# A change to a kernel

A Trainium2 kernel in raw Bass. Each change is traced through the code before it is run; then its result is given, and at the end why.

## The inputs

From the reference program:

~~~python
D_MODEL = 1024
BATCH = 1
SEQ = 512
DEPTH = 1
HEAD_DIM = 128
HEADS_PER_GROUP = 4
ATTN_GROUPS = ((128, 1), (512, 4), (2048, 16))
N_ATTN_GROUPS = len(ATTN_GROUPS)
ATTN_HEADS = HEADS_PER_GROUP * N_ATTN_GROUPS
ATTN_QK_WIDTH = ATTN_HEADS * HEAD_DIM
ATTN_OUT_WIDTH = HEADS_PER_GROUP * HEAD_DIM
BLOCK = 128
ROPE_THETA = 500000.0
ROPE_DIM = HEAD_DIM // 4
SSM_WIDTH = 512
SSM_GROUP = 16
SSM_GROUPS = SSM_WIDTH // SSM_GROUP
SSM_STATE = 64
DT_MIN = 0.001
DT_MAX = 0.1
D_FF = -(-8 * D_MODEL // (3 * 256)) * 256
PLE_DIM = 256
EPS = 1e-6
IN_WIDTH = 3 * ATTN_QK_WIDTH + SSM_WIDTH + 2 * D_MODEL
D_RNN = 1280
RNN_BLOCK = 64
N_RNN_BLOCKS = D_RNN // RNN_BLOCK
CONV_WIDTH = 4
LRU_C = 8.0
N_HEADS_MLA = 16
QK_NOPE = 64
QK_ROPE = 32
V_HEAD = 64
Q_LORA = 384
KV_LORA = 256
ROPE_THETA_2 = 10000.0
Q_BLOCK = 128
D_FF_2 = 2816
FFN_CONV = 3
D_IN = D_RNN + Q_LORA + KV_LORA + QK_ROPE + 2 * D_MODEL
_drawn_inputs = setup_inputs
def setup_inputs(seed=0):
    out = dict(first_inputs(seed))
    for name, value in second_inputs(seed + 1).items():
        if name != "x":
            out[name + "_2"] = value
    return out
def setup_inputs(seed=0):
    import zlib
    import numpy as np
    out = dict(_drawn_inputs(seed))
    spreads = {}
    factors = {'g_mix': 4.196,
     'a_re': 64.0,
     'a_im': 3.316,
     'log_dt': 3.399,
     'b_re': 4.681,
     'b_im': 4.644,
     'c_re': 4.599,
     'c_im': 4.662,
     'b_ada_2': 3.9,
     'norm1_g_2': 8.0,
     'conv_b_2': 7.179,
     'b_gate_a_2': 64.0,
     'b_gate_x_2': 59.294,
     'q_norm_g_2': 8.0,
     'w_uq_2': 2.888,
     'kv_norm_g_2': 8.0,
     'norm2_g_2': 8.0,
     'ffn_conv_b_2': 34.467,
     'final_g_2': 7.57}
    for name, (base, spread) in spreads.items():
        noise = np.random.default_rng([zlib.crc32(name.encode()), seed]).standard_normal(out[name].shape)
        drawn = base * np.exp(spread * noise) if base else spread * noise
        out[name] = __import__('jax').numpy.asarray(drawn.astype(out[name].dtype))
    for name, factor in factors.items():
        out[name] = (out[name] * factor).astype(out[name].dtype)
    return out
~~~

## The kernel

This version passes the check below. Parts that the changes do not touch are left out, as marked.

~~~python
import math
from contextlib import ExitStack
import numpy as np
import concourse.bass as bass
from concourse import mybir
F32 = mybir.dt.float32
F32R = mybir.dt.float32r
BF16 = mybir.dt.bfloat16
I32 = mybir.dt.int32
ALU = mybir.AluOpType
ACT = mybir.ActivationFunctionType
AX = mybir.AxisListType.X
ADD, SUB, MUL, MAX, MIN = ALU.add, ALU.subtract, ALU.mult, ALU.max, ALU.min
T = 512
CB = 8
W = CB * 128
NRAW, NHL = 4, 3
# ... lines 18 to 25 left out
SMALL = [("g_mix", 8), ("g_ffn", 8), ("g_final", 8), ("n1", 8), ("n2", 8), ("gf2", 8), ("b_ada", 48),
         ("convw", 40), ("convb", 10), ("ba", 10), ("bx", 10), ("lru", 10), ("qg", 3), ("kg", 2),
# ... lines 28 to 33 left out
    _o += _w
NSMALL = _o
HALF, S_N1, S_N2, S_GF = 94, 32, 40, 48
ST_M, ST_D, ST_1, ST_2, ST_R1, ST_R12, ST_V2, ST_K, ST_Q, ST_N3, ST_F, ST_SP, ST_MM, ST_MD = (
# ... lines 38 to 51 stand in the diff
        "turned": "bTp vtr ptr0 ptr1 rows otr"}.items():
    for _kind in _kinds.split():
        SHARED[_kind] = _sem
class Counts:
# ... lines 56 to 63 left out
    def sig(self, kind, *key, by=1):
        name = SHARED.get(kind, kind)
        n = self.total.get(name, 0) + by
        self.total[name] = n
        if (kind,) + key in self.value:
            raise ValueError(f"{kind} {key} twice")
        self.value[(kind,) + key] = n
        return self.sem(kind), by
    def at(self, kind, *key):
        if self.known is None:
            return self.sem(kind), 1
        return self.sem(kind), self.known[(kind,) + key]
# ... lines 76 to 84 left out
XG, RBS = [(22, 23), (24, 25), (26, 27), (28, 29), (67, 68), (69, 70), (71, 72), (73, 74)], 66
N1 = [(2 * k, 2 * k + 1) for k in range(8)]
# ... lines 87 to 93 left out
QT, KT, VT, VN, PT_, PR = (51, 54), (52, 55), (53, 56), (57, 58), (61, 62), (59, 60)
# ... lines 95 to 99 left out
GATE = [57, 53, 77, 55, 56, 76, 59, 60, 61, 62, 58, 79, 51, 52, 75, 54]
SIG, NORMED = (43, 44), (42, 43, 44)
HS = range(34, 42)
# ... lines 103 to 105 left out
SILU = (73, 74, 75)
CR, WADA, PART, POS2 = 20, (22, 24, 26), 28, 29
RC2, RS2, RST, KEEP = 76, 77, 78, 79
NN = [(51 + 2 * k, 52 + 2 * k) for k in range(8)]
XC, XR, XX = range(0, 10), range(10, 20), range(20, 30)
# ... lines 111 to 113 left out
QL, KL = [(49, 50), (30, 31), (72, 73)], [(32, 33), (47, 48)]
KR = 74
GRNN = HS
VS = [[42, 43, 44, 45], [46, 67, 68, 69]]
GMLA = range(0, 8)
YM = [(8 + j, 16 + j) for j in range(8)]
# ... lines 120 to 125 stand in the diff
DIL = (1, 4, 16)
SCALE = 1.0 / math.sqrt(128.0)
SC2 = 1.0 / math.sqrt(96.0)
SHUF = list(range(16, 32)) + list(range(16))
# ... lines 130 to 133 left out
def program(nc, blocks, wst, xT, pT, small, consts, pos1, pos2, cT, wadaT, bcmp, ccmp, gblk, spare, spare2, us, ys, out):
    ctx = ExitStack()
    with ctx:
        def sb(name, shape, dt=F32):
            return ctx.enter_context(nc.sbuf_tensor(name, shape, dt))
        raw = sb("raw", [128, NRAW * W])
# ... lines 140 to 142 left out
        ident = sb("ident", [128, 128])
        ones = sb("ones", [128, 128])
        maskb = sb("maskb", [128, 3 * 128], BF16)
        identb = sb("identb", [128, 128], BF16)
        mod = sb("mod", [128, 48])
        scl = sb("scl", [128, 96])
        stat = sb("stat", [128, 240])
# ... lines 150 to 157 left out
        B = [ctx.enter_context(nc.psum_tensor(f"bank{i}", [128, 512], F32))[:, :] for i in range(8)]
        counts = Counts(nc, ctx)
        sig, at = counts.sig, counts.at
        def now(kind):
            return counts.sem(kind), counts.total[kind]
        def F(i, n=1):
            return tf[i] if n == 1 else wide[i]
        def R(i):
            return tr[i]
# ... lines 167 to 170 left out
        first, done = {}, {}
        def made(name, m):
            return at("blk", done[name, m])
# ... lines 174 to 183 left out
        def tensor(e):
# ... lines 185 to 200 left out
            def proj(name, m, bank, ops, ks=None, k0=0, need=None):
                for k in range(len(ops)) if ks is None else ks:
                    if need:
                        e.wait_ge(*at("oplo", need, k))
                    hi, lo = ops[k]
                    blk(name, k0 + k, m, bank, R(hi), R(lo), k == 0, k == len(ops) - 1)
            def proj2(a, ma, ba, b, mb, bb, ops, need, k0=0):
                for k in range(len(ops)):
                    proj(a, ma, ba, ops, [k], k0, need)
                    proj(b, mb, bb, ops, [k], k0)
            def total(name, acc, bank, last=7):
                e.wait_ge(*at("acc", name, last))
                for j in range(4):
                    ins = e.matmul(bank[:, j:j + 1], F(acc)[:, j * 128:(j + 1) * 128], ones[:, 0:1], start=True, stop=True,
                                   skip_group_check=True)
                ins.then_inc(*sig("tot", name))
            def total2(name, acc, bank):
                e.wait_ge(*at("acc", name, 6))
                for j in range(4):
                    e.matmul(bank[:, j:j + 1], F(acc)[:, j * 128:(j + 1) * 128], ones[:, 0:1], start=j == 0, stop=False,
                             skip_group_check=True)
            def total3(name, tmp, bank):
                e.wait_ge(*at("sq", name, 7))
                for j in range(4):
                    ins = e.matmul(bank[:, j:j + 1], F(tmp)[:, j * 128:(j + 1) * 128], ones[:, 0:1], start=False, stop=True,
                                   skip_group_check=True)
                ins.then_inc(*sig("tot", name))
            def busy(bank, n):
                for _ in range(n):
                    e.matmul(bank[:, 128:256], ones[:, :], ones[:, :], start=True, stop=True)
            def spread(name, dg, bank):
                e.wait_ge(*at("dg", name))
                e.matmul(bank, ones[:, :], F(dg), start=True, stop=True).then_inc(*sig("rb", name))
# ... lines 234 to 274 left out
            def values(b):
                g = b % 3
                e.wait_ge(*at("pt1" if g == 0 else "pt0", b))
                vn, p0, p1 = F(VN[b % 2]), F(PT_[0]), F(PT_[1])
# ... lines 279 to 402 left out
            def bank(*freed_by):
                e.wait_ge(*at(*freed[-4]))
                freed.append(freed_by)
                return B[(len(freed) - 5) % 4]
            ba, bb = bank("ap", 0), bank("ap", 1)
# ... lines 408 to 413 left out
            ba, bb = bank("h_out", 0), bank("h_out", 1)
# ... lines 415 to 423 left out
            for hf in range(2):
                for m in range(11 * hf, 11 * hf + 11):
                    ba, bb = bank("silu", m), bank("fu_ev", m)
                    if m == 0:
                        proj2("fg", m, ba, "fu", m, bb, N1, "n2")
                    else:
                        proj("fg", m, ba, N1)
                        proj("fu", m, bb, N1)
                for k in range(11):
                    if k == 0:
                        ba, bb = bank("h_fd", hf, 0), bank("h_fd", hf, 1)
                    e.wait_ge(*at("oplo", "fa", 11 * hf + k))
                    proj("fd", (hf, 0), ba, ACTS, [k], 11 * hf)
# ... lines 437 to 455 stand in the diff
                    e.wait_ge(*at("gw", 4))
                else:
                    e.wait_ge(*at("lru_i", i - 1))
                for c in range(2):
                    for x in range(2):
                        of, to = slice(64 * x, 64 * x + 64), slice(64 * (x ^ c), 64 * (x ^ c) + 64)
# ... lines 462 to 470 stand in the diff
                    b_ = bank("krsh")
# ... lines 472 to 479 stand in the diff
                if m == 18:
                    spread("nk", 75, B[6])
                if m == 19:
                    e.wait_ge(*at("x2", 7))
                    spread("nq", 71, B[7])
            for hf in range(2):
                bs = []
                for k in range(2):
# ... lines 488 to 495 left out
                    if hf == 0:
                        e.wait_ge(*at("oplo", "kl", k))
                    hi, lo = KL[k]
# ... lines 499 to 506 left out
            ba, bb = bank("pr_ev", 0), bank("pr_ev", 1)
# ... lines 508 to 546 left out
            def mscore(h, n):
                bk, w = B[3 + (n + 1) % 2], (n + 1) * 128
# ... lines 549 to 562 left out
                e.matmul(bk[:, 0:w], F(QM[h % 2])[K, n * 128:(n + 1) * 128], F(KM[h % 2])[K, 0:w], start=True, stop=True,
                         skip_group_check=True)
                e.matmul(bk[:, n * 128:w], identb[:, :], maskb[:, m_diag:m_diag + 128], start=False, stop=True,
                         skip_group_check=True).then_inc(*sig("msc", h, n))
            def mturn(h, kb):
                bk = B[5 + kb % 2]
# ... lines 569 to 687 left out
            ba, bb = bank2(0, "h_o2", 0), bank2(1, "h_o2", 1)
# ... lines 689 to 698 left out
            for hf in range(2):
                for m in range(11 * hf, 11 * hf + 11):
                    ba, bb = bank2(p, "cv_g", m), bank2(p + 1, "cv_u", m)
# ... lines 702 to 707 left out
                ba, bb = bank2(p, "h_dn", hf, 0), bank2(p + 1, "h_dn", hf, 1)
# ... lines 709 to 734 left out
        def scalar(e):
            ready = [0]
            def prep(b):
                for c in range(ready[0], min(b // CB + 3, NCHUNK)):
                    e.wait_ge(*at("w%d" % (c % NRAW), c))
                    if c >= NHL:
                        e.wait_ge(*at("blk", CB * (c - NHL + 1) - 1))
                    e.activation(whi[:, c % NHL * W:(c % NHL + 1) * W], raw[:, c % NRAW * W:(c % NRAW + 1) * W],
                                 ACT.Copy).then_inc(*sig("hi", c))
                    ready[0] = c + 1
            def start_of(name, m):
                prep(first.get((name, m), 0))
            def square(name, k, src, acc, tmp, scale=1.0):
                if k > 2:
                    e.wait_ge(*at("acc", name, k - 2))
                e.activation(F(acc if k == 0 else tmp[k % 2]), src, ACT.Square, scale=scale).then_inc(*sig("sq", name, k))
# ... lines 751 to 781 left out
            def u_raw(j):
# ... lines 783 to 794 left out
            def exps(b, part):
# ... lines 796 to 802 left out
                for n, o, w in parts:
                    c = ST_D + g * 16 + n * 4 + h
                    ins = e.activation(F(PR[part])[:, o:o + w], B[2 + part][:, o:o + w], ACT.Exp, scale=SCALE,
                                       bias=scl[:, 4 * (b % 2) + n:4 * (b % 2) + n + 1], accum_out=stat[:, c:c + 1])
# ... lines 807 to 829 left out
            def ssm_direct(j):
                e.wait_ge(*at("direct", j))
                t, b7 = (x.rearrange("p (k c) -> p k c", k=4) for x in (F(TT), B[7]))
                for r in range(4):
                    rs, o = slice(32 * r, 32 * r + 32), 32 * (3 - r)
# ... lines 835 to 977 left out
            for hf in range(2):
                for m in range(11 * hf, 11 * hf + 11):
                    if m:
                        start_of("fg", m)
                    if m % 11:
                        e.wait_ge(*at("fu_ev", m - 1))
                        e.activation(R(ACTS[(m - 1) % 11][0]), F(SILU[(m - 1) % 3]), ACT.Copy).then_inc(*sig("ophi", "fa", m - 1))
                    if m == 1:
                        e.wait_ge(*at("lru_a"))
                        e.activation(stat[:, ST_SP + 10:ST_SP + 20], stat[:, ST_SP:ST_SP + 10], ACT.Exp).then_inc(*sig("lru_z"))
                        e.wait_ge(*at("cT"))
                        e.activation(F(CR, 2), F(CR, 2), ACT.Silu).then_inc(*sig("cr"))
                    if m:
                        start_of("fu", m)
                    e.wait_ge(*made("fg", m))
                    if m >= 3:
                        e.wait_ge(*at("oplo", "fa", m - 3))
                    e.activation(F(SILU[m % 3]), B[p % 4], ACT.Silu).then_inc(*sig("silu", m))
# ... lines 996 to 999 left out
                e.activation(R(ACTS[10][0]), F(SILU[m % 3]), ACT.Copy).then_inc(*sig("ophi", "fa", m))
                prep(first.get(("fd", (hf, 0)), 0) + 16)
                p += 8
# ... lines 1003 to 1016 stand in the diff
                if m:
                    sums(m - 1)
                e.wait_ge(*made("pg", m))
                e.activation(F(SILU[m % 2]), B[m % 4], ACT.Sigmoid).then_inc(*sig("pg_s", m))
# ... lines 1021 to 1031 stand in the diff
                e.wait_ge(*at("lru_g", i, 1))
                for x in range(2):
                    to, of = slice(64 * x, 64 * x + 64), slice(64 - 64 * x, 128 - 64 * x)
                    ins = e.activation(F(XX[i])[to, :], B[5][of, :], ACT.Sigmoid, bias=col("bx", i)[to, :])
                ins.then_inc(*sig("lru_i", i))
            def lru_tanh(i):
                e.wait_ge(*at("lru_ix", i))
                e.activation(F(XC[i]), F(XR[i]), ACT.Tanh, scale=stat[:, ST_SP + 50 + i:ST_SP + 51 + i]).then_inc(*sig("lru_t", i))
            def lru_exp(i):
                e.wait_ge(*at("lru_m", i))
                e.activation(F(XR[i]), F(XR[i]), ACT.Exp, scale=stat[:, ST_SP + 60 + i:ST_SP + 61 + i]).then_inc(*sig("lru_e", i))
            def lru_sqrt(i):
                e.activation(F(XC[i]), F(XC[i]), ACT.Sqrt).then_inc(*sig("lru_q", i))
            def lru_hi(i):
                e.wait_ge(*at("lru_h", i))
                e.activation(R(YR[i][0]), F(XC[i]), ACT.Copy).then_inc(*sig("ophi", "yr", i))
# ... lines 1048 to 1202 left out
            for m in range(8):
                if m >= 2:
                    start_of("pm", m)
                e.wait_ge(*at("gmla", m))
                e.activation(F(GMLA[m]), F(GMLA[m]), ACT.Sigmoid).then_inc(*sig("gmla_s", m))
                if m:
                    e.wait_ge(*at("mg2", m - 1))
                    e.activation(R(NN[m - 1][0]), F(GMLA[m - 1]), ACT.Copy).then_inc(*sig("ophi", "mg2", m - 1))
            prep(first.get(("out2", 0), 0))
            e.wait_ge(*at("mg2", 7))
            e.activation(R(NN[7][0]), F(GMLA[7]), ACT.Copy).then_inc(*sig("ophi", "mg2", 7))
            prep(first.get(("out2", 0), 0) + 8)
            for m in range(8):
                if m >= 2:
                    start_of("out2", m)
                e.wait_ge(*at("h_o2", m))
                square("n3", m, F(HS[m]), 24, (25, 26))
            prep(first.get(("up", 0), 0))
# ... lines 1221 to 1227 stand in the diff
                    if m:
                        start_of("up", m)
                    if m % 11:
                        e.wait_ge(*at("ua", m - 1))
                        e.activation(R(ACTS2[(m - 1) % 11][0]), F(CG[(m - 1) % 3]), ACT.Copy).then_inc(*sig("ophi", "ua", m - 1))
                    e.wait_ge(*made("up", m))
                    if m >= 3:
                        e.wait_ge(*at("oplo", "ua", m - 3))
                    e.activation(F(CG[m % 3]), B[p % 4], ACT.Identity, bias=col("fcb", m), scale=col("fcw", 88 + m)).then_inc(
# ... lines 1237 to 1241 left out
                    e.wait_ge(*made("up", 22 + m))
                    e.activation(F(CU[m % 3]), B[(p + 1) % 4], ACT.Identity, bias=col("fcb", 22 + m),
                                 scale=col("fcw", 110 + m)).then_inc(*sig("cv1", m))
# ... lines 1245 to 1267 left out
        def vector(e):
            ready = [0]
            def prep(b):
                for c in range(ready[0], min(b // CB + 3, NCHUNK)):
                    ready[0] = c + 1
                    if not on_pool(c):
                        h = c % NHL * W
                        e.wait_ge(*at("hi", c))
                        e.tensor_tensor(wlo[:, h:h + W], raw[:, c % NRAW * W:(c % NRAW + 1) * W], whi[:, h:h + W].bitcast(F32),
                                        SUB).then_inc(*sig("lov", c))
            def start_of(name, m):
                prep(first.get((name, m), 0))
            def then(ins):
                ins.then_inc(*sig("dve", counts.total.get("dve", 0)))
                e.wait_ge(*now("dve"))
            def add_up(name, k, acc, tmp):
                e.wait_ge(*at("sq", name, k))
                if k > 1:
                    e.wait_ge(*at("acc", name, k - 1))
                e.tensor_tensor(F(acc), F(acc), F(tmp[k % 2]), ADD).then_inc(*sig("acc", name, k))
            def variance(name, bank, width, so):
                e.wait_ge(*at("tot", name))
# ... lines 1290 to 1297 stand in the diff
            def scaled(name, n, src, g, rb, w, ops, ahead=()):
                e.wait_ge(*at("rb", name))
                for k in range(n + 1):
                    if 3 <= k < n:
                        e.wait_ge(*at("oplo", name, k - 3))
                    if k < n:
                        e.scalar_tensor_tensor(out=F(w[k % len(w)]), in0=F(src[k]), scalar=g(k), in1=rb, op0=MUL,
                                               op1=MUL).then_inc(*sig("w", name, k))
                    if k:
# ... lines 1307 to 1314 stand in the diff
                        e.scalar_tensor_tensor(out=F(w[k % 3]), in0=F(HS[k]), scalar=scl[:, so + k:so + k + 1], in1=rb, op0=MUL,
                                               op1=MUL).then_inc(*sig("w", name, k))
                    if k:
                        hi, lo = ops[k - 1]
                        e.wait_ge(*at("ophi", name, k - 1))
                        e.scalar_tensor_tensor(out=R(lo), in0=F(w[(k - 1) % 3]), scalar=mod[:, sh + k - 1:sh + k],
                                               in1=R(hi).bitcast(F32), op0=ADD, op1=SUB).then_inc(*sig("oplo", name, k - 1))
            def sincos(kind, src, tmp):
                then(e.tensor_scalar(tmp, src, 1.0 / (2 * math.pi), MAGIC, MUL, ADD))
                then(e.tensor_scalar(tmp, tmp, MAGIC, None, SUB))
# ... lines 1325 to 1331 left out
            e.memset(ones[:, :], 1.0).then_inc(*sig("ones"))
            e.memset(scl[:, HALF + 1:HALF + 2], 1e-6)
            e.memset(scl[:, HALF:HALF + 1], -0.5).then_inc(*sig("half"))
# ... lines 1335 to 1340 left out
            for k in range(8):
                hi, lo = XG[k]
# ... lines 1343 to 1403 left out
            def inputs():
# ... lines 1405 to 1407 left out
                bb = [half(F(BB), 0), half(F(BB), 1)]
# ... lines 1409 to 1589 left out
            for m in range(8):
# ... lines 1591 to 1594 left out
                s, gs = F(SIG[m % 2]), F(GATE[8 + m])
# ... lines 1596 to 1646 left out
                then(e.tensor_scalar(acc_, acc_, 8.0, None, MUL))
                then(e.tensor_scalar(r_, lru, -4.0, 0.0, MUL, MAX))
                then(e.tensor_tensor(r_, r_, acc_, ADD))
                then(e.tensor_scalar(rn_, r_, -2.0, None, MUL))
# ... lines 1651 to 1659 stand in the diff
                e.scalar_tensor_tensor(out=scl[:, S_N1:S_N1 + 8], in0=mod[:, 8:16], scalar=1.0, in1=col("n1", 0, 8), op0=ADD, op1=MUL)
                then(e.scalar_tensor_tensor(out=scl[:, S_N2:S_N2 + 8], in0=mod[:, 32:40], scalar=1.0, in1=col("n2", 0, 8), op0=ADD,
                                            op1=MUL))
                e.tensor_tensor(scl[:, S_GF:S_GF + 8], scl[:, S_N1:S_N1 + 8], col("g_final", 0, 8), MUL).then_inc(*sig("mod"))
            p = 0
            for hf in range(2):
                for m in range(11 * hf, 11 * hf + 11):
# ... lines 1667 to 1681 left out
                    e.wait_ge(*made("fu", m))
                    e.tensor_tensor(F(SILU[m % 3]), F(SILU[m % 3]), B[(p + 1) % 4], MUL).then_inc(*sig("fu_ev", m))
# ... lines 1684 to 1686 left out
                low("fa", m, F(SILU[m % 3]), *ACTS[10])
# ... lines 1688 to 1690 left out
                for m in range(8):
                    if m >= 2:
                        start_of("fd", (hf, m))
                    if hf and m >= 2:
                        low("h2", m - 1, F(HS[m - 1]), *N1[m - 1])
                    e.wait_ge(*made("fd", (hf, m)))
# ... lines 1697 to 1702 stand in the diff
            low("h2", 7, F(HS[7]), *N1[7])
# ... lines 1704 to 1715 stand in the diff
                e.wait_ge(*at("pg_s", m))
# ... lines 1717 to 1738 stand in the diff
                                                 in1=x[:, k:512], op0=MUL, op1=ADD)
                    if k < 3:
                        then(ins)
                ins.then_inc(*sig("conv", i))
            def x2(k):
                if k == 0:
                    e.wait_ge(*at("rb", "r1"))
                e.scalar_tensor_tensor(out=F(HS[k]), in0=F(HS[k]), scalar=col("g_final", k), in1=B[7], op0=MUL, op1=MUL).then_inc(
                    *sig("x2", k))
            def lru_max(i):
                e.wait_ge(*at("lru_t", i))
                e.tensor_tensor(F(XC[i]), F(XC[i]), F(RST), MAX).then_inc(*sig("lru_m", i))
# ... lines 1751 to 1755 left out
            def lru_x(i):
                e.wait_ge(*at("lru_b", i))
                e.wait_ge(*at("lru_q", i))
                e.tensor_tensor(F(XX[i]), F(XX[i]), F(XC[i]), MUL).then_inc(*sig("lru_xv", i))
            def lru_scan(i):
                e.wait_ge(*at("lru_xv", i))
                e.tensor_tensor_scan(F(XC[i]), F(XR[i]), F(XX[i]), 0.0, MUL, ADD).then_inc(*sig("lru_h", i))
            def rope_k():
                e.wait_ge(*made("in2", 15))
                e.tensor_tensor(F(75), B[3], F(RC2), MUL)
                e.stream_shuffle(F(47), B[3], SHUF).then_inc(*sig("krsh"))
                e.wait_ge(*at("krsh"))
                then(e.tensor_tensor(F(47), F(47), F(RS2), MUL))
                e.tensor_tensor(F(KR), F(75), F(47), ADD).then_inc(*sig("kr"))
            def latent(name, n, tiles, gname, rb, ops):
                e.wait_ge(*at("rb", "n" + name[0]))
                for k in range(n):
                    e.scalar_tensor_tensor(out=F(tiles[k]), in0=F(tiles[k]), scalar=col(gname, k), in1=rb, op0=MUL,
                                           op1=MUL).then_inc(*sig("w", name, k))
            for m in range(2, 24):
                start_of("in2", m)
                if m == 2:
# ... lines 1778 to 1785 stand in the diff
                    add_up("nq", 1, 72, (30, 31))
                if m == 14:
                    add_up("nq", 2, 72, (30, 31))
                if 11 <= m <= 13:
# ... lines 1790 to 1855 left out
                e.tensor_tensor(F(RM[1]), F(RM[1]), F(RS2), MUL).then_inc(*sig("mrot", g))
            def mrope(h):
                to = slice(64, 96) if h % 2 == 0 else slice(0, 32)
# ... lines 1859 to 1917 left out
            for m in range(8):
# ... lines 1919 to 1922 left out
                e.wait_ge(*made("pm", m))
# ... lines 1924 to 1932 left out
            for m in range(8):
                if m >= 2:
                    start_of("out2", m)
                if m >= 2:
                    add_up("n3", m - 1, 24, (25, 26))
                e.wait_ge(*at("h%d" % m, 2))
                e.wait_ge(*made("out2", m))
                e.scalar_tensor_tensor(out=F(HS[m]), in0=B[m % 4], scalar=mod[:, 16 + m:17 + m], in1=F(HS[m]), op0=MUL,
                                       op1=ADD).then_inc(*sig("h_o2", m))
            prep(first.get(("up", 0), 0))
# ... lines 1943 to 1950 stand in the diff
                return e.scalar_tensor_tensor(out=F(t)[:, 2:512], in0=bk[:, 0:510], scalar=col("fcw", mt), in1=F(t)[:, 2:512],
                                              op0=MUL, op1=ADD)
            p = 0
            for hf in range(2):
                for m in range(11 * hf, 11 * hf + 11):
                    if m:
                        start_of("up", m)
# ... lines 1958 to 1964 left out
                    conv2(CU[m % 3], B[(p + 1) % 4], 22 + m).then_inc(*sig("cv_u", m))
                    e.wait_ge(*at("cv_u", m))
                    e.wait_ge(*at("cv_s", m))
                    e.tensor_tensor(F(CG[m % 3]), F(CG[m % 3]), F(CU[m % 3]), MUL).then_inc(*sig("ua", m))
# ... lines 1969 to 1988 left out
        def gpsimd(e):
            ready = [0]
            def prep(b):
                for c in range(ready[0], min(b // CB + 3, NCHUNK)):
                    ready[0] = c + 1
                    if on_pool(c):
                        h = c % NHL * W
                        e.wait_ge(*at("hi", c))
                        e.tensor_tensor(wlo[:, h:h + W], raw[:, c % NRAW * W:(c % NRAW + 1) * W], whi[:, h:h + W].bitcast(F32),
                                        SUB).then_inc(*sig("log", c))
            def start_of(name, m):
                prep(first.get((name, m), 0))
            def root(name, so):
                e.wait_ge(*at("var", name))
                st = stat[:, so:so + 4]
                e.tensor_tensor(st, st, scl[:, HALF:HALF + 1].to_broadcast([128, 4]), ALU.pow).then_inc(*sig("rstd", name))
            def then(ins):
                ins.then_inc(*sig("pool", counts.total.get("pool", 0)))
                e.wait_ge(*now("pool"))
# ... lines 2008 to 2016 left out
            def square():
                e.tensor_tensor(u1, cur_r, cur_r, MUL)
                e.tensor_tensor(u2, cur_i, cur_i, MUL)
                then(e.tensor_tensor(nxt, cur_r, cur_i, MUL))
                e.tensor_tensor(cur_r, u1, u2, SUB)
                then(e.tensor_tensor(cur_i, nxt, nxt, ADD))
# ... lines 2023 to 2053 left out
            bb = [half(F(BB), 0), half(F(BB), 1)]
            def product(j, n0, n, src, dst, conjugate):
# ... lines 2056 to 2065 left out
                for hf in range(2):
                    rs, o = slice(64 * hf, 64 * hf + 64), 16 * hf
# ... lines 2068 to 2073 left out
            def ssm_bl(j):
# ... lines 2075 to 2081 left out
                for hf in range(2):
                    rs, o = slice(64 * hf, 64 * hf + 64), 16 * hf
# ... lines 2084 to 2087 left out
            def ssm_cp(j):
# ... lines 2089 to 2093 left out
                for hf in range(2):
                    rs, o = slice(64 * hf, 64 * hf + 64), 16 * hf
# ... lines 2096 to 2116 left out
            def rotation(j):
# ... lines 2118 to 2137 left out
                e.memset(scl[:, 17:18], 0.0).then_inc(*sig("rot", j))
# ... lines 2139 to 2146 left out
            e.wait_ge(*at("brep", 3, 1))
            e.wait_ge(*at("bu", 3))
            for g in SHARE[:2]:
                e.memset(R(g)[0:64, :].bitcast(F32), 0.0)
            e.memset(R(SHARE[2])[0:64, :].bitcast(F32), 0.0).then_inc(*sig("share0"))
            ssm_out(3)
            for m in range(8):
                start_of("out", m)
            start_of("pp", 1)
            root("n2", ST_2)
            for m in range(8):
# ... lines 2158 to 2166 stand in the diff
                if 3 <= m <= 12:
                    i = m - 3
                    e.wait_ge(*at("lru_i", i))
                    e.tensor_tensor(F(XX[i]), F(XX[i]), F(XC[i]), MUL).then_inc(*sig("lru_ix", i))
                if m == 17:
                    root("nk", ST_K)
                    root("nq", ST_Q)
            prep(first.get(("out2", 0), 0))
            prep(first.get(("up", 0), 0))
            root("n3", ST_N3)
            prep(CB * NCHUNK)
        def sync(e):
            ready = [0]
            def chunks(n):
                for c in range(ready[0], min(n, NCHUNK)):
# ... lines 2182 to 2184 left out
                    e.dma_start(raw[:, c % NRAW * W:(c % NRAW + 1) * W], wst[c]).then_inc(*sig("w%d" % (c % NRAW), c, by=16))
# ... lines 2186 to 2218 left out
            for j in range(4):
                if j == 3:
                    until("in", 43)
                    e.wait_ge(*at("sc", 11, 0))
                    e.dma_start(F(SELP)[0:64, :], consts[0:64, 640:1152]).then_inc(*sig("selp", by=16))
                until("in", (3 * j + 6) % 3 * 4 + (3 * j + 6) // 3 if j < 2 else 40 + 9 * (j - 2))
                e.wait_ge(*at("y4", j))
                e.dma_start(ys[j], F(Y4)).then_inc(*sig("ysd", j, by=16))
# ... lines 2227 to 2231 left out
                for k in range(4):
                    e.dma_start(dst[32 * k:32 * k + 32], src[:, :, k, :]).then_inc(*sig("yj%d" % j, k, by=16))
            until("ap", 7)
            for k in range(2):
                e.dma_start(F(P_RAW[k]), pT[k]).then_inc(*sig("pT%d" % k, by=16))
            for k in range(8):
                e.dma_start(F(HS[k]), xT[k]).then_inc(*sig("h%d" % k, 0, by=16))
            until("pp", 0)
            e.wait_ge(*made("ga", 7))
            e.dma_start(F(POS2).bitcast(I32), pos2[:, :]).then_inc(*sig("pos2", by=16))
# ... lines 2242 to 2248 stand in the diff
                        until("fu" if u % 2 else "fg", u // 2 + 2)
                    elif u < 26:
                        until("fd", (0, max(u - 18, 0)))
                    else:
                        until("fu" if u % 2 else "fg", (u - 8) // 2 + 2)
                    e.wait_ge(*at("ada", u))
                e.dma_start(F(WADA[m % 3], 2), wadaT[m]).then_inc(*sig("wa%d" % (m % 3), m, by=16))
            until("pg", 1)
            e.wait_ge(*made("fd", (1, 7)))
            for i in range(5):
                e.dma_start(F(GW[i]), gblk[i]).then_inc(*sig("gw", i, by=16))
            for k in range(8):
                until("in2", 3 + k)
                e.wait_ge(*at("x2", k))
                e.dma_start(spare[k], F(HS[k])).then_inc(*sig("h%d" % k, 1, by=16))
            for m in range(8):
# ... lines 2265 to 2267 left out
                e.dma_start(spare2[m], F(GRNN[m])).then_inc(*sig("sp%d" % m, 0, by=16))
# ... lines 2269 to 2313 left out
def lay_out(x):
    f = np.float32
    rs = np.concatenate
    invf1 = (np.float32(500000.0) ** (-np.arange(16, dtype=f) * f(2.0) / f(32))).astype(f)
    invf2 = (np.float32(10000.0) ** (-np.arange(16, dtype=f) / f(16))).astype(f)
    parts = dict(
# ... lines 2320 to 2323 left out
        ba=columns(x["b_gate_a_2"], 10), bx=columns(x["b_gate_x_2"], 10), lru=columns(x["lru_param_2"], 10),
# ... lines 2325 to 2345 left out
    for c, (bn, cn) in enumerate((("b_re", "c_re"), ("b_im", "c_im"))):
        for g in range(32):
            i, half = g // 2, g % 2
            bc[64 * half:64 * half + 64, c, i, :] = x[bn][0, g]
            cc[64 * half:64 * half + 64, c, i, :] = np.asarray(x[cn][0, g]).T
    gb = np.zeros((5, 128, 2, 2, 128), f)
    for i in range(10):
        for c, n in enumerate(("w_gate_a_2", "w_gate_x_2")):
            for s in range(2):
                gb[i // 2, 64 * s:64 * s + 64, i % 2, c, 64 * s:64 * s + 64] = x[n][0, 2 * i + s]
    c_ = np.ascontiguousarray
# ... lines 2357 to 2363 stand in the diff
    w2 = x["w_in_2"][0]
    z = lambda r, c: np.zeros((r, c), f)
    kr = w2[:, 1920:1952]
    in2 = np.concatenate([w2[:, :1920], kr, z(1024, 32), kr, z(1024, 32), w2[:, 1952:]], axis=1)
    uq = x["w_uq_2"][0].reshape(384, 16, 96)
    ukv = x["w_ukv_2"][0].reshape(256, 16, 128)
    ws = {"in": x["w_in"][0], "ap": x["w_attn_proj"][0], "ga": x["w_glu_a"][0], "gb": x["w_glu_b"][0],
          "out": x["w_out"][0], "fg": x["w_ffn_gate"][0], "fu": x["w_ffn_up"][0], "fd": x["w_ffn_down"][0],
          "pg": x["w_ple_gate"][0], "pp": x["w_ple_proj"][0], "in2": in2, "uq": uq[:, :, :64].reshape(384, 1024), "ur": uq[:, :, 64:].reshape(384, 512),
          "uk": ukv[:, :, :64].reshape(256, 1024), "uv": ukv[:, :, 64:].reshape(256, 1024),
# ... lines 2374 to 2398 left out
~~~

## The check

Each version is built for the chip and then run in the instruction-level simulator with its race detector on. The run must end, and the outputs must be finite and agree with the reference within bounds. A version can fail by a data race, a semaphore race, a deadlock, NaN or inf, wrong values, a read of memory that it has not written, or a refusal by the build. The simulator fills memory that was never written with NaN and refuses most reads of bytes that still belong to an earlier tile. The race detector takes semaphore waits and drains, with what follows from them, as order. Queue order serves between TensorE's matmuls and transposes, except in the row-tile case below; on another engine it does not order a compute instruction's write after an earlier compute instruction's read, whatever the distance. It also counts as data races, when nothing orders them, two engines on one PSUM bank and 32-partition quadrant, reads included; two matmuls from different row tiles of one tiling mode into one bank and quadrant; and two Pool instructions in which different Q7 cores both read or both write the same 16 partitions, the cores being counted from each operand's start partition. A wait on an engine's compute instruction covers its earlier compute instructions. Most reads of SBUF or PSUM bytes last written under another tensor's name are refused, padding included.

## Change 1, to the kernel above

~~~diff
--- before.py
+++ after.py
@@ -38,14 +38,14 @@
     0, 48, 96, 100, 104, 108, 112, 116, 120, 124, 128, 132, 202, 218)
 SHARED = {}
 for _sem, _kinds in {
-        "copied": "hi_a u_raw rb_sb bT ple lat grnn uv_a gmla rows_sb sel_r vn T y4 brep qn q_sb kn k_sb v_sb gs fin_a kr_a",
+        "copied": "hi_a u_raw rb_sb bT ple lat grnn uv_a gmla rows_sb sel_r vn T y4 brep qn q_sb kn k_sb v_sb shrow raw rawb gs fin_a kr_a",
         "sigmoids": "gate gsig gb_s pg_s lru_r lru_i grnn_s gmla_s",
         "tables": "dt sin cos lru_z cr gelu rex",
         "lru_act": "lru_t lru_e lru_q root",
         "angles": "lo_a ang ang1 ang2 rel wts lru_a mod pow bpad masks",
         "residual": "h_out h_fd h_pg h_o2 h_dn x2 inv fin",
         "gated": "ap ga_ev mg fu_ev pr_ev mg2_ev mg2 ua",
-        "lru_dve": "lru_m lru_b mrot lru_xv lru_h conv krsh kr kr_set",
+        "lru_dve": "rawn lru_m lru_b mrot lru_xv lru_h conv krsh kr kr_set",
         "ssm_pool": "u rot bz bl cp state pow share0", "lru_pool": "lru_ix",
         "roped": "ropes ropeq ropek",
         "ssm_dve": "ssm_t scan yt lam",
@@ -120,6 +120,7 @@
 QM, KM, PM, PTM, RM = (70, 71), (75, 78), 34, ((24, 25, 26, 27), (28, 29, 39, 40)), (79, 74)
 GR2 = [66, 65, 64, 63, 62, 70, 71, 75]
 ACTS2 = [(42 + 2 * m, 43 + 2 * m) for m in range(11)]
+XS = [(20, 21), (22, 23), (24, 25), (26, 27), (28, 29), (42, 43), (44, 45), (46, 47)]
 OG, OT = range(0, 8), range(8, 16)
 CG, CU = (64, 65, 66), (67, 68, 69)
 WIDE = {CP: 3, CR: 2, WADA[0]: 2, WADA[1]: 2, WADA[2]: 2, PM: 5}
@@ -437,19 +438,18 @@
                     proj("fd", (hf, 1), bb, ACTS, [k], 11 * hf)
                 for m in range(2, 8):
                     proj("fd", (hf, m), bank("h_fd", hf, m), ACTS, k0=11 * hf)
+                    if hf and m == 2:
+                        spread("sh0", 42, B[4])
+                        spread("sh1", 43, B[5])
             ba, bb = bank("pg_s", 0), bank("pg_s", 1)
             proj2("pg", 0, ba, "pg", 1, bb, N1, "h2")
             for m in range(2, 8):
                 proj("pg", m, bank("pg_s", m), N1)
-            busy(B[6], 8)
-            total2("r1", 51, B[4])
-            total2("r12", 52, B[5])
-            total3("r1", 56, B[4])
-            total3("r12", 58, B[5])
-            busy(B[6], 10)
-            spread("r12", 53, B[6])
-            spread("r1", 54, B[7])
-            busy(B[4], 5)
+            def sums(bank, tile, by, start):
+                for j in range(4):
+                    ins = e.matmul(bank[:, j:j + 1], F(tile)[:, j * 128:(j + 1) * 128], by, start=start and j == 0, stop=not start,
+                                   skip_group_check=True)
+                return ins
             def gate_rnn(i):
                 e.wait_ge(*at("conv", i))
                 if i == 0:
@@ -462,9 +462,33 @@
                         o = i % 2 * 256 + c * 128 + 64 * x
                         ins = e.matmul(B[4 + c][to, :], F(GW[i // 2])[of, o:o + 64], F(XC[i])[of, :], start=True, stop=True)
                     ins.then_inc(*sig("lru_g", i, c))
-            ba, bb = bank("conv", 0), bank("conv", 1)
-            proj2("in2", 0, ba, "in2", 1, bb, NN, "nn")
-            for m in range(2, 24):
+            ba, bb = bank("raw", 0), bank("raw", 1)
+            eps = scl[:, HALF + 1:HALF + 2]
+            for k in range(8):
+                e.wait_ge(*at("oplo", "xs", k))
+                proj("in2", 0, ba, XS, [k])
+                proj("in2", 1, bb, XS, [k])
+                if k == 1:
+                    e.wait_ge(*at("shrow", 1))
+                    e.wait_ge(*at("acc", "r12", 6))
+                    sums(B[4], 52, ones[:, 0:1], True)
+                    e.wait_ge(*at("acc", "r1", 6))
+                    sums(B[4], 72, eps, False)
+                if k == 2:
+                    e.wait_ge(*at("sq", "r12", 7))
+                    sums(B[4], 58, ones[:, 0:1], False)
+                    e.wait_ge(*at("sq", "r1", 7))
+                    sums(B[4], 50, eps, False).then_inc(*sig("tot", "r12"))
+                if k == 4:
+                    spread("r12", 48, B[6])
+                if k == 5:
+                    total2("r1", 72, B[5])
+                    total3("r1", 50, B[5])
+            ba, bb = bank("conv", 2), bank("conv", 3)
+            proj2("in2", 2, ba, "in2", 3, bb, NN, "nn")
+            spread("r1", 30, B[7])
+            gate_rnn(0)
+            for m in range(4, 24):
                 if m < 10:
                     b_ = bank("conv", m)
                 elif m == 15:
@@ -472,8 +496,8 @@
                 else:
                     b_ = bank("lat", m - 10) if m < 15 else bank("grnn", m - 16)
                 proj("in2", m, b_, NN)
-                if 2 <= m < 12:
-                    gate_rnn(m - 2)
+                if m < 13:
+                    gate_rnn(m - 3)
                 if m == 16:
                     total("nk", 73, B[4], 1)
                     total("nq", 72, B[5], 2)
@@ -1003,14 +1027,21 @@
                 for m in range(8):
                     if m >= 2:
                         start_of("fd", (hf, m))
+                    if hf and m == 3:
+                        for c in range(2):
+                            e.wait_ge(*at("rb", "sh%d" % c))
+                            e.activation(F(CR, 2)[:, 512 * c:512 * c + 512], B[4 + c], ACT.Copy).then_inc(*sig("shrow", c))
                     if hf:
                         e.wait_ge(*at("h_fd", 1, m))
                         e.activation(R(N1[m][0]), F(HS[m]), ACT.Copy).then_inc(*sig("ophi", "h2", m))
             prep(first.get(("pg", 0), 0) + 8)
             def sums(m):
                 e.wait_ge(*at("h_pg", m))
-                square("r1", m, F(HS[m]), 51, (55, 56))
                 square("r12", m, F(HS[m]), 52, (57, 58), scale=col("g_final", m))
+                square("r1", m, F(HS[m]), 72, (55, 50))
+                if m == 0:
+                    e.wait_ge(*at("ada", 49))
+                e.activation(R(XS[m][0]), F(HS[m]), ACT.Copy, scale=scl[:, S_GF + m:S_GF + m + 1]).then_inc(*sig("ophi", "xs", m))
             for m in range(8):
                 if m >= 2:
                     start_of("pg", m)
@@ -1021,11 +1052,16 @@
             prep(first.get(("in2", 0), 0))
             sums(7)
             for k in range(8):
-                if k == 1:
-                    e.wait_ge(*at("rb", "r1"))
                 e.wait_ge(*at("w", "nn", k))
                 e.activation(R(NN[k][0]), F(SILU[k % 3]), ACT.Identity, bias=mod[:, k:k + 1]).then_inc(*sig("ophi", "nn", k))
-            prep(first.get(("in2", 0), 0) + 8)
+                if k == 3:
+                    prep(first.get(("in2", 0), 0) + 8)
+            for i in range(2):
+                e.wait_ge(*made("in2", i))
+                e.activation(F(48 + i), B[i], ACT.Copy).then_inc(*sig("raw", i))
+            for i in range(2):
+                e.wait_ge(*at("rawn", i))
+                e.activation(F(48 + i), F(48 + i), ACT.Identity, bias=stat[:, 235 + i:236 + i]).then_inc(*sig("rawb", i))
             def lru_sigmoids(i):
                 e.wait_ge(*at("lru_g", i, 0))
                 e.activation(F(XR[i]), B[4], ACT.Sigmoid, bias=col("ba", i)).then_inc(*sig("lru_r", i))
@@ -1221,7 +1257,8 @@
             for k in range(8):
                 e.wait_ge(*at("w", "n3", k))
                 e.activation(R(N1[k][0]), F(CU[k % 3]), ACT.Identity, bias=mod[:, 24 + k:25 + k]).then_inc(*sig("ophi", "n3", k))
-            prep(first.get(("up", 0), 0) + 8)
+                if k == 3:
+                    prep(first.get(("up", 0), 0) + 8)
             p = 0
             for hf in range(2):
                 for m in range(11 * hf, 11 * hf + 11):
@@ -1290,8 +1327,10 @@
                 e.tensor_scalar(stat[:, so:so + 4], bank[:, 0:4], 1.0 / width, 1e-6, MUL, ADD).then_inc(*sig("var", name))
             def diagonal(name, so, tile):
                 e.wait_ge(*at("rstd", name))
-                e.tensor_tensor(F(tile).rearrange("p (j c) -> p j c", j=4), ident[:, :].unsqueeze(1).to_broadcast([128, 4, 128]),
-                                stat[:, so:so + 4].unsqueeze(2).to_broadcast([128, 4, 128]), MUL).then_inc(*sig("dg", name))
+                diag4(F(tile), stat[:, so:so + 4]).then_inc(*sig("dg", name))
+            def diag4(to, four):
+                return e.tensor_tensor(to.rearrange("p (j c) -> p j c", j=4), ident[:, :].unsqueeze(1).to_broadcast([128, 4, 128]),
+                                four.unsqueeze(2).to_broadcast([128, 4, 128]), MUL)
             def low(name, k, src, hi, lo):
                 e.wait_ge(*at("ophi", name, k))
                 e.tensor_tensor(R(lo), src, R(hi).bitcast(F32), SUB).then_inc(*sig("oplo", name, k))
@@ -1307,8 +1346,10 @@
                         low(name, k - 1, F(w[(k - 1) % len(w)]), *ops[k - 1])
                     if k in ahead:
                         prep((ahead.index(k) + 4) * CB)
-            def modulated(name, rb, w, ops, so, sh):
+            def modulated(name, rb, w, ops, so, sh, ahead):
                 for k in range(9):
+                    if k == 5:
+                        prep(ahead)
                     if 3 <= k < 8:
                         e.wait_ge(*at("oplo", name, k - 3))
                     if k < 8:
@@ -1651,9 +1692,12 @@
             def ada(m):
                 if m == 0:
                     e.wait_ge(*at("cr"))
+                if m == 48:
+                    e.wait_ge(*at("shrow", 1))
                 e.wait_ge(*at("wa%d" % (m % 3), m))
                 w = F(WADA[m % 3], 2)
-                e.tensor_tensor_reduce(w, w, F(CR, 2), 1.0, 0.0, MUL, ADD, F(PART)[:, m:m + 1]).then_inc(*sig("ada", m))
+                to = F(PART)[:, m:m + 1] if m < 48 else stat[:, 187 + m:188 + m]
+                e.tensor_tensor_reduce(w, w, F(CR, 2), 1.0, 0.0, MUL, ADD, to).then_inc(*sig("ada", m))
             def modulation():
                 e.wait_ge(*at("ada", 47))
                 then(e.tensor_tensor(mod[:, :], F(PART)[:, 0:48], col("b_ada", 0, 48), ADD))
@@ -1697,6 +1741,10 @@
                     e.tensor_tensor(F(HS[m]), F(HS[m]), B[(p + m) % 4], ADD).then_inc(*sig("h_fd", hf, m))
                     if hf and m == 0:
                         low("h2", 0, F(HS[0]), *N1[0])
+                        for c in range(2):
+                            diag4(F(42 + c), mod[:, 4 * c:4 * c + 4]).then_inc(*sig("dg", "sh%d" % c))
+                    if hf and m in (5, 6):
+                        ada(43 + m)
                     if hf == 0:
                         ada(18 + m)
                 p += 8
@@ -1704,12 +1752,18 @@
             prep(first.get(("pg", 0), 0) + 8)
             def sums(m):
                 if m:
-                    add_up("r1", m, 51, (55, 56))
                     add_up("r12", m, 52, (57, 58))
+                    add_up("r1", m, 72, (55, 50))
+            def xs_lo(k):
+                hi, lo = XS[k]
+                e.wait_ge(*at("ophi", "xs", k))
+                e.scalar_tensor_tensor(out=R(lo), in0=F(HS[k]), scalar=scl[:, S_GF + k:S_GF + k + 1], in1=R(hi).bitcast(F32), op0=MUL,
+                                       op1=SUB).then_inc(*sig("oplo", "xs", k))
             for m in range(8):
                 if m >= 2:
                     start_of("pg", m)
                     sums(m - 2)
+                    xs_lo(m - 2)
                 if m == 7:
                     sums(6)
                 s = F(SILU[m % 2])
@@ -1717,22 +1771,24 @@
                 then(e.tensor_tensor(s, s, F(PLE[m]), MUL))
                 e.tensor_tensor(F(HS[m]), F(HS[m]), s, ADD).then_inc(*sig("h_pg", m))
             prep(first.get(("in2", 0), 0))
-            r1, r12 = stat[:, ST_R1:ST_R1 + 4], stat[:, ST_R12:ST_R12 + 4]
-            v2 = stat[:, ST_V2:ST_V2 + 4]
-            e.wait_ge(*at("tot", "r1"))
-            e.tensor_scalar(r1, B[4][:, 0:4], 1.0 / 1024, 1e-6, MUL, ADD)
+            xs_lo(6)
+            xs_lo(7)
             e.wait_ge(*at("tot", "r12"))
-            then(e.tensor_scalar(v2, B[5][:, 0:4], 1.0 / 1024, None, MUL))
-            e.scalar_tensor_tensor(out=r12, in0=r1, scalar=1e-6, in1=v2, op0=MUL, op1=ADD).then_inc(*sig("var", "r12"))
-            diagonal("r12", ST_R12, 53)
-            diagonal("r1", ST_R1, 54)
-            e.wait_ge(*at("mod"))
+            e.tensor_scalar(stat[:, ST_R12:ST_R12 + 4], B[4][:, 0:4], 1.0 / 1024, 1e-12, MUL, ADD).then_inc(*sig("var", "r12"))
+            diagonal("r12", ST_R12, 48)
             e.wait_ge(*at("rb", "r12"))
-            modulated("nn", B[6], SILU, NN, S_GF, 0)
-            prep(first.get(("in2", 0), 0) + 8)
+            modulated("nn", B[6], SILU, NN, S_GF, 0, first.get(("in2", 0), 0) + 8)
+            variance("r1", B[5], 1024, ST_R1)
+            for i in range(2):
+                e.wait_ge(*at("raw", i))
+                e.tensor_tensor(F(48 + i), F(48 + i), B[6], MUL).then_inc(*sig("rawn", i))
+            diagonal("r1", ST_R1, 30)
             def conv(i):
-                x, bk = F(XC[i]), B[i % 4]
-                e.wait_ge(*made("in2", i))
+                x, bk = F(XC[i]), B[i % 4] if i >= 2 else F(48 + i)
+                if i >= 2:
+                    e.wait_ge(*made("in2", i))
+                else:
+                    e.wait_ge(*at("rawb", i))
                 then(e.tensor_scalar(x, bk, col("convw", 30 + i), col("convb", i), MUL, ADD))
                 for k in (1, 2, 3):
                     ins = e.scalar_tensor_tensor(out=x[:, k:512], in0=bk[:, 0:512 - k], scalar=col("convw", (3 - k) * 10 + i),
@@ -1778,8 +1834,8 @@
                     conv(0)
                 if m <= 10:
                     conv(m - 1)
-                if m < 10:
-                    x2(m - 2)
+                if 4 <= m < 12:
+                    x2(m - 4)
                 if 5 <= m <= 14:
                     lru_max(m - 5)
                 if m == 13:
@@ -1943,8 +1999,7 @@
             variance("n3", B[6], 1024, ST_N3)
             diagonal("n3", ST_N3, 25)
             e.wait_ge(*at("rb", "n3"))
-            modulated("n3", B[7], CU, N1, S_N2, 24)
-            prep(first.get(("up", 0), 0) + 8)
+            modulated("n3", B[7], CU, N1, S_N2, 24, first.get(("up", 0), 0) + 8)
             def conv2(t, bk, mt):
                 then(e.scalar_tensor_tensor(out=F(t)[:, 1:512], in0=bk[:, 0:511], scalar=col("fcw", 44 + mt), in1=F(t)[:, 1:512],
                                             op0=MUL, op1=ADD))
@@ -2158,9 +2213,7 @@
                 start_of("pg", m)
             prep(first.get(("in2", 0), 0))
             root("r12", ST_R12)
-            e.wait_ge(*at("var", "r12"))
-            e.tensor_tensor(stat[:, ST_R1:ST_R1 + 4], stat[:, ST_R1:ST_R1 + 4], scl[:, HALF:HALF + 1].to_broadcast([128, 4]),
-                            ALU.pow).then_inc(*sig("rstd", "r1"))
+            root("r1", ST_R1)
             prep(first.get(("in2", 0), 0) + 8)
             for m in range(2, 24):
                 start_of("in2", m)
@@ -2242,7 +2295,7 @@
             until("pp", 7)
             e.wait_ge(*at("rb", "n2"))
             e.dma_start(F(CR, 2), cT[:, :]).then_inc(*sig("cT", by=16))
-            for m in range(48):
+            for m in range(50):
                 if m >= 3:
                     u = m - 3
                     if u < 18:
@@ -2357,7 +2410,7 @@
     return dict(
         xT=c_(x["x"][0].T).reshape(8, 128, T), pT=c_(x["p"][0, 0].T).reshape(2, 128, T), small=small, consts=consts,
         pos1=c_(np.broadcast_to(x["positions"], (128, T))), pos2=c_(np.broadcast_to(x["positions_2"], (128, T))),
-        cT=c_(np.broadcast_to(x["c_2"], (128, 1024))), wadaT=c_(x["w_ada_2"][0].T).reshape(48, 128, 1024),
+        cT=c_(np.broadcast_to(x["c_2"], (128, 1024))), wadaT=rs([x["w_ada_2"][0].T, x["w_in_2"][0][:, :256].T]).reshape(50, 128, 1024),
         bcmp=bc.reshape(128, 512), ccmp=cc.reshape(128, 512), gblk=gb.reshape(5, 128, 512))
 def stream(x, blocks):
     f = np.float32
~~~

### Trace

1. The hunks in order.
- SHARED: shrow, raw, rawb join "copied"; rawn joins "lru_dve".
- XS: operand pairs in tiles 20-29 and 42-47.
- Tensor, fd loop: spreads sh0, sh1 from tiles 42, 43 into B[4], B[5].
- Tensor: old totals removed; `sums` added; in2 0, 1 run on XS into B[0], B[1]; r12 total in B[4], r1 total in B[5]; spreads from tiles 48, 30; gate_rnn index becomes m-3.
- Scalar: shrow copies B[4+c] into CR; squares use 72, (55, 50); XS hi; prep at k == 3; raw and rawb on tiles 48, 49.
- Vector: diag4; `modulated` gains prep at k == 5; ada 48, 49 write stat 235, 236; xs_lo; new variance order; conv 0, 1 read tiles 48, 49; x2 moved to m-4.
- Gpsimd: `root("r1")`. Sync: 50 wada loads. Host: wadaT has 50 slabs.

2. Shared semaphores. shrow, raw, rawb are incremented only by ScalarE, rawn only by VectorE, as the visible members of their groups are. The Trainium skill (PSUM) gives these queues as strict FIFO, so each count has one meaning.

3. Algebra. Old r12 = 1e-6*(S1/1024 + 1e-6) + S12/1024. New B[4] holds S12 + 1e-6*S1, then /1024 + 1e-12: equal. The first `sums` has start only at j == 0. The Trainium skill (PSUM) states that this clears the bits of the whole bank, so j = 1..3 overwrite and later calls add; the shift rows left in columns 0:4 are overwritten. `eps` is scl column 95, memset to 1e-6. For in2 0, 1: W·(HS*S_GF)*rstd + W·shift, the shift term being ada 48, 49 into stat[187+48], stat[187+49] = 235, 236, inside 240 columns and the columns rawb reads. ST_MD starts at 218; its width is left out.

4. Shift row. Does diag4 into tiles 42, 43 at hf = 1, m = 0 hit a live tile? SIG and NORMED belong to earlier phases; the ACTS tile list is left out. The place where `modulation()` is called is also left out. TensorE waits dg, then writes B[4], B[5]; the shrow copy waits rb. The write to CR (20, 21) follows ada(47) and modulation's read through dg, rb. WADA slot 48 % 3 = 0 waits ada 45, slot 1 waits ada 46; `until("fu", 20)` and `until("fg", 21)` are existing blocks. ada(48) runs after h_fd(1,5) and needs shrow 1, issued at scalar m = 3 after the spreads at tensor m = 2: no cycle.

5. XS writes. XS[0].hi is tile 20, read by ada 48, 49: closed by `e.wait_ge(*at("ada", 49))`. XS[1], XS[2] overlap WADA 22-25, covered by the same wait; lo writes wait ophi xs, which carries it. Tiles 26, 27 were last read by ada(47), covered. Tile 28 (PART) was read by modulation before ada 49. Tile 29 (POS2) reader is left out. Tiles 42, 43: scalar sums(5) follows the rb waits. How R and F views are named is left out, though N1 and XC already share tiles 0-15 across both views.

6. Squares. Tile 72 at k = 0, tmp (55, 50): k = 1 to 50, k = 2 to 55, k = 3 to 50 after acc 1, k = 7 to 50 after acc 5. TensorE reads 72 after acc 6 and 50 after sq 7, matching `tmp[7 % 2]`; 58 likewise. Whether PLE or ACTS hold 72, 50 or 42-49 is left out.

7. PSUM readers of new placement.
- B[4]: write waits shrow 1; VectorE var r12 waits tot; gate_rnn(0) rewrites after conv 0, later on VectorE.
- B[5]: total2 after the shrow wait; `variance("r1")` reads before conv 0.
- B[6]: modulated and rawn read on VectorE only. B[7]: spread r1 waits dg r1; x2(0) waits rb.
- B[0], B[1]: ScalarE raw copies wait made; `bank("conv", 4)` waits freed[-4] = ("raw", 0), m = 5 waits ("raw", 1), m = 6 waits ("conv", 2). conv 2, 3 read B[2], B[3], the banks taken third and fourth.

8. Tile 48. diagonal r12 writes, spread reads at k = 4, raw 0 writes after made("in2", 0), the k = 7 block, later in TensorE order. Tile 49 is QL[0] and 48 is KL[1] lo, written after lat copies from m ≥ 10, which wait conv 6 through `bank`. Tile 30: spread r1 precedes block 10 on TensorE, so nq squares come after.

9. XC, XR, XX against XS and N1. conv 0 writes tile 0 after rawb, hence after pg matmuls. XX[0] = 20 is written after lru_g 0, past all XS reads on TensorE. N3 tile 24 lies far later.

10. Deadlock by weights. Eight blocks make a chunk; in2 0, 1 take chunks c0, c0+1 if aligned, in2 2, 3 take c0+2, c0+3. `prep(first)` readies up to c0+2, `prep(first+8)` readies c0+3, waiting blk CB*(c0+1)-1, the last block of c0. With interleaved order that is k = 3, with plain order k = 7 of in2 0. Scalar calls it after ophi nn 3, which needs spread r12 at k = 4. TensorE reaches k = 5, 6, 7 with waits acc r1 6, sq r1 7, oplo xs only, all earlier than modulated, so either order completes. VectorE's prep at k = 5 waits hi, which needs ophi nn 3, from w nn 3: done. At k = 5 oplo nn 4 needs ophi nn 4, after the scalar prep, which needs only TensorE and the DMA. For n3: chunk first+3 waits the last block of the first up chunk. If interleaved, that is k = 1 of the pair, needing oplo n3 1, issued at vector k = 2 after ophi 1: no cycle. If the first chunk held eight blocks of one output it would need oplo 7 and hang. `blk` and the block list are left out; proj2 issues interleaved and the stream follows issue order by `first`/`done`, which fits the first case.

11. Gpsimd: root r12, root r1, then prep(first+8). root r1 waits var r1, issued after modulated; in2 2, 3 may need a Pool lo for c0+3. var r1 needs tot r1 (k = 5) and modulated, neither needing c0+3's lo. VectorE rawn waits raw, after scalar ophi nn 7: fine. spread r1 after proj2 waits dg r1, which waits on nothing behind that spread.

12. gate_rnn: 0 before the loop, m = 4..12 gives 1..9, each once. gate_rnn(1) after in2 4 waits conv 1 and lru_i 0; scalar placement of lru_sigmoids is left out, and gates now come later or equal. x2(m-4) for m = 4..11 gives 0..7; x2(0) waits spread r1, before in2 4. Removed scalar wait on rb r1 guarded tiles 51-54; NN[0] hi (51), NN[0] lo (52, acc r12) and 58 now follow rb r12, after the sums reading them; 55 was read by add_up r1 6 on VectorE before w nn. The removed mod wait: xs_lo reads S_GF after ophi xs, carried by ada 49. Tile 72 is later the nq accumulator, after block 10.

13. Weighing. No printed line gives a certain fault. Possible ones rest on left-out tile lists (step 4, 6) and block order (step 10). The riskiest new access is the XS hi write over CR and WADA, closed by `e.wait_ge(*at("ada", 49))`. The forecast is a pass.

Verdict before the run: it passes the check (chance of passing: 66 in 100).

### Result

The version passed the check.

## Why change 1 passed

A near version deadlocked:

~~~text
DeadlockException: Deadlock detected!
simulate(): machine quiescent with 44 timeline(s) still parked — deadlock:
  core 0 I-11199: parked on SemWait { wait: SyncWait { sync_type: semaphore, id: 165, ant_name: Some("s_w"), wait_mode: sem_ge_imm, wait_value: Some(35), wait_reg: None }, receive_overhead_ns: 8 }
  core 0 I-14175: parked on SemWait { wait: SyncWait { sync_type: semaphore, id: 154, ant_name: Some("s_hi"), wait_mode: sem_ge_imm, wait_value: Some(222), wait_reg: None }, receive_overhead_ns: 7 }
[cut]
~~~

From that version to this one:

~~~diff
--- before.py
+++ after.py
@@ -1258,5 +1258,6 @@
                 e.wait_ge(*at("w", "n3", k))
                 e.activation(R(N1[k][0]), F(CU[k % 3]), ACT.Identity, bias=mod[:, 24 + k:25 + k]).then_inc(*sig("ophi", "n3", k))
-            prep(first.get(("up", 0), 0) + 8)
+                if k == 3:
+                    prep(first.get(("up", 0), 0) + 8)
             p = 0
             for hf in range(2):
~~~

The easiest place to break is the `prep(ahead)` that `modulated` now runs at `k == 5` on VectorE. Where the chunk is not `on_pool` (that function is left out), it waits on `hi` for the next weight chunk before issuing `w n3 5`. The rule comes from the code: an engine's later instructions stay behind its `wait_ge`, so ScalarE must issue that `hi` copy before it waits for `w n3 5`.

The near version left `prep(first.get(("up", 0), 0) + 8)` after the scalar loop. ScalarE waited for `w n3 5`, VectorE waited for `hi`, and each signal lay behind the other's wait. The message fits: I-11199 is parked on `s_w` ≥ 35 and I-14175 on `s_hi` ≥ 222. It names no engines; these are likely the scalar n3 loop and VectorE's prep. The original kernel had the same scalar line, protected by VectorE's prep standing after `modulated`.

`if k == 3:` breaks the cycle. The copy then waits on its DMA and on `blk CB * (c - NHL + 1) - 1`. With interleaved blocks that start in the middle of a chunk, that is k = 1 of the first fused `up` pair. That block needs `oplo n3 1`, which VectorE issues at k = 2, ahead of its prep. The nn loop carries the same move; no run of a version without it is shown.

On a chip. No chip run of this version is shown, and a pass in the simulator leaves that open.

The trace in hindsight. Step 10 decided it: it followed both preps at k = 3 and k = 5 and found no cycle, though it spelled out VectorE's `hi` wait for nn alone.

Step 12 is false in "guarded tiles 51-54". The removed wait stood at `k == 1`, so it covered NN[1] = (53, 54) onward, not NN[0] = (51, 52). Step 5 is false in "N1 and XC already share tiles 0-15": `XC` is `range(0, 10)`, so the two share tiles 0-9.

Steps 3 to 6 rested on left-out lines: the ST_MD width, the tile lists and the place of `modulation()`. Step 10 guessed the block order. The pass settles these for the check: no race, refused read, hang or wrong value arose.

To carry over. When a wait on another engine's signal is moved earlier into a loop, check that the producing engine issues that signal before it waits on anything the loop emits after the moved wait. Check it at every call of the shared helper, here both nn and n3.
